# A change to a kernel

A Trainium2 kernel in raw Bass. Each change is traced through the code before it is run; then its result is given, and at the end why.

## The inputs

From the reference program:

~~~python
D_MODEL = 1024
BATCH = 1
SEQ = 256
DEPTH = 1
HEAD_DIM = 64
N_HEADS_DIL = 8
N_HEADS_MOBA = 8
N_HEADS_SELF = N_HEADS_DIL + N_HEADS_MOBA
DIL_WIDTH = N_HEADS_DIL * HEAD_DIM
MOBA_WIDTH = N_HEADS_MOBA * HEAD_DIM
MIX_WIDTH = DIL_WIDTH + MOBA_WIDTH
DILATION_PAIRS = ((128, 1), (512, 4), (2048, 16))
MOBA_BLOCK = 256
MOBA_TOPK = 3
MOBA_QCHUNK = 16
N_BUCKETS = 32
MAX_DISTANCE = 2048
N_MEM = 256
N_HEADS_MEM = 4
HEAD_DIM_MEM = D_MODEL // N_HEADS_MEM
D_FF = 2816
CONV_WIDTH = 3
EPS = 1e-6
NEG_INF = -1e30
DEPTH_2 = 2
GRID_W = 64
CTX_LEN = 256
N_Q_HEADS = 8
N_KV_HEADS = 2
GQA_GROUP = N_Q_HEADS // N_KV_HEADS
HEAD_DIM_2 = 128
ATTN_WIDTH = N_Q_HEADS * HEAD_DIM_2
KV_WIDTH = N_KV_HEADS * HEAD_DIM_2
ROPE_THETA = 10000.0
ROPE_FREQS = HEAD_DIM_2 // 4
Q_BLOCK = 128
ATTN_SCALE = 1.0 / math.sqrt(HEAD_DIM_2)
GMLP_WIDTH = D_MODEL
GMLP_GROUPS = 4
GMLP_GROUP_DIM = GMLP_WIDTH // GMLP_GROUPS
CHUNK = 128
CONV_WIDTH_2 = D_MODEL
CONV_KERNEL = 31
N_BRANCHES = 3
def setup_inputs(seed=0):
    out = dict(first_inputs(seed))
    for name, value in second_inputs(seed + 1).items():
        if name != "x":
            out[name + "_2"] = value
    return out
def setup_inputs(seed=0):
    import zlib
    import numpy as np
    out = dict(_drawn_inputs(seed))
    spreads = {}
    factors = {'g_out_dil': 4.975,
     'g_out_moba': 4.935,
     'g_cross': 8.0,
     'g_mem': 8.0,
     'g_ffn': 4.575,
     'conv_b': 6.783,
     'ctx_2': 2.95,
     'q_norm_g_2': 8.0,
     'k_norm_g_2': 8.0,
     'conv_b_2': 7.782,
     'conv_norm_b_2': 8.0}
    for name, (base, spread) in spreads.items():
        noise = np.random.default_rng([zlib.crc32(name.encode()), seed]).standard_normal(out[name].shape)
        drawn = base * np.exp(spread * noise) if base else spread * noise
        out[name] = __import__('jax').numpy.asarray(drawn.astype(out[name].dtype))
    for name, factor in factors.items():
        out[name] = (out[name] * factor).astype(out[name].dtype)
    return out
~~~

## The kernel

This version passes the check below. Parts that the changes do not touch are left out, as marked.

~~~python
import math
from contextlib import ExitStack
import numpy as np
import concourse.bass as bass
from concourse import mybir
F32 = mybir.dt.float32
F32R = mybir.dt.float32r
I32 = mybir.dt.int32
ALU = mybir.AluOpType
ACT = mybir.ActivationFunctionType
AX = mybir.AxisListType
P = 128
S = 256
D = 1024
KT = D // P
NQ = 4
NW = 512
# ... lines 18 to 26 left out
HD2, QH, KVH = 128, 8, 2
Q_OFF, K_OFF = 0, 1024
GU_OFF, GV_OFF, CG_OFF, GATE_OFF = 1536, 2560, 3584, 5632
# ... lines 30 to 32 left out
class Step:
    def __init__(self, kind, after=None, **args):
        self.kind, self.after = kind, after or {}
        self.of = args.get("of")
        self.l, self.s, self.h, self.g = args.get("l"), args.get("s"), args.get("h"), args.get("g")
        self.c, self.j, self.half = args.get("c"), args.get("j"), args.get("half")
        self.res, self.xn, self.src, self.dst = args.get("res"), args.get("xn"), args.get("src"), args.get("dst")
        self.slot, self.own, self.out = args.get("slot"), args.get("own"), args.get("out")
        self.scale, self.shift, self.imm, self.banks = (args.get(k) for k in ("scale", "shift", "imm", "banks"))
        self.ready, self.wait, self.tab, self.tk = (args.get(k) for k in ("ready", "wait", "tab", "tk"))
        self.rq, self.rk, self.gv, self.gu = (args.get(k) for k in ("rq", "rk", "gv", "gu"))
        self.job, self.taps, self.rb_free = (args.get(k) for k in ("job", "taps", "rb_free"))
# ... lines 45 to 70 left out
def make_plan():
    jobs = []
    def job(evac, w, n0, typ, slot, k0=0, nk=KT, n=NW, ready=None, **args):
        units = [[0, 1], [2, 3], [4, 5], [6, 7]] if nk == 8 else [[0, 1], [2, 3], [4], [5]]
        jb = Step("job", evac=evac, w=w, n0=n0, typ=typ, slot=slot, k0=k0, nk=nk, cols=n, units=units,
# ... lines 76 to 78 left out
    def put(jb, q, kind, **args):
        p = Step(kind, **args)
        jb.aux[q].append(p)
        return p
# ... lines 83 to 86 left out
    def transposed(jb, q, src, slot, ready, scale=None, shift=None, imm=1.0, banks=(0, 1, 2, 3)):
        return put(jb, q, "T", src=src, slot=slot, scale=scale, shift=shift, imm=imm, banks=banks,
# ... lines 89 to 91 left out
    def ada_job():
        a = ada[n_ada[0]]
        n_ada[0] += 1
        return job("ada", f"ada{a['l']}", a["c"] * NW, "C", None, l=a["l"], c=a["c"], ready={0: [("pp_c4", None, 0, 1)]})
# ... lines 96 to 106 left out
    j_qa = job("cp", "w_in", 0, "W", 0, ready=u, dst=("qT", 0))
    j_ka = job("cp", "w_in", 512, "W", 0, ready=u, dst=("qT", 1))
    j_va = job("cp", "w_in", 1024, "A", 0, ready=u, dst=("Yc", 0))
    j_va.after = {"act": [("pp_cols", None, 0, 1)]}
    j_qb = job("cp", "w_in", 1536, "W", 0, ready=u, dst=("RA", 0))
    j_qb.after = {"act": [("t_pe", t_m, 4, 4)]}
    j_kb = job("cp", "w_in", 2048, "W", 0, ready=u, dst=("RA", 1))
    j_vb = job("cp", "w_in", 2560, "A", 0, ready=u, dst=("Yc", 1))
    a3 = ada_job()
    um = quarters(t_m)
    j_km0 = job("cp", "w_kv", 0, "W", 1, ready=um, dst=("TT", 0))
    j_km1 = job("cp", "w_kv", 512, "W", 1, ready=um, dst=("TT", 1))
    a4 = ada_job()
    j_vm0 = job("cp", "w_kv", 1024, "A", 1, ready=um, dst=("cres", 0))
    j_vm0.after = {"act": [("pn_xn", st_m, 1, 1)]}
    j_vm1 = job("cp", "w_kv", 1536, "A", 1, ready=um, dst=("cres", 1))
    hosts = [j_qb, j_kb, j_vb, j_km0, j_km1, j_vm0, j_vm1]
    hosts = [j_qb, j_kb, j_vb, a3, j_km0, j_km1, j_vm0, j_vm1]
    srcs = {0: [("cp_done", j_va, 1, 1)], 1: [("cp_done", j_vb, 1, 1)]}
    last = None
    for g in range(8):
        h = hosts[g]
# ... lines 129 to 133 left out
    yn = put(a5, 0, "y_norm", slot=2)
    y_ready = {0: [("yn_lo", None, 0, 1)], 2: [("yn_lo", None, 0, 2)]}
    j_o0 = job("res", "w_out", 0, "A", 2, ready=y_ready, res="x")
    j_o1 = job("res", "w_out", 512, "A", 2, res="x")
    def cross_norm(col, jb, wait_job, q0=0, jt=None, qt=2, slot=0):
        st = put(jb, q0, "pn_stat", res="x", xn="RB",
                 after={"act": [("res_done", wait_job, 1, 1)], "dve": []})
        return transposed(jt or jb, qt, "RB", slot, [("pn_xn", st, 1, 1)], scale=("C1", col))
    a7, a8 = ada_job(), ada_job()
    t_c = cross_norm(24, a7, j_o1, jt=a8, qt=0)
    j_q0 = job("cp", "w_q", 0, "W", 0, ready=quarters(t_c), dst=("qT", 0))
    j_q1 = job("cp", "w_q", 512, "W", 0, dst=("qT", 1))
    mh = [ada_job() for _ in range(5)]
    mas = []
    for h in range(HEADS_MEM):
        m = put(mh[h], 0, "ma", h=h, slot=1, ready=[("cp_done", j_q1, 1, 1)])
        put(mh[h], 3, "maT", of=m)
        put(mh[h + 1], 1, "maV", of=m)
        mas.append(m)
    j_mo0 = job("res", "w_o", 0, "A", 1, ready={q: [("ma_lo", mas[q], 1, 1)] for q in range(4)}, res="x")
    j_mo1 = job("res", "w_o", 512, "A", 1, res="x")
    put(mh[4], 3, "ctx_load", after={"pool": [("ma_pv", mas[3], 1, 1)]})
    a14, a15 = ada_job(), ada_job()
    t_f = cross_norm(32, a14, j_mo1, jt=a15, qt=0)
    def gate_up(c):
        n = min(NW, FF1 - c * NW)
        slot = 1 + (c // 2) % 2
        gj = job("cgate", "w_gate", c * NW, "W", 0, n=n, ready=quarters(t_f), c=c)
        uj = job("up", "w_up", c * NW, "W", 0, n=n, c=c, out=slot)
        uj.gate = gj
        return uj
    def down(k, ups, nk):
        r = {0: [("up_lo", ups[0], 1, 1)], 2: [("up_lo", ups[1], 1, 1)]}
        return [job("res", "w_down", n * NW, "A", 1 + k % 2, k0=k * KT, nk=nk, ready=r, res="x") for n in range(2)]
    def mods(jb, jt, l, s):
        m = put(jb, 0, "modfin", l=l, s=s)
        put(jt, 0, "modT", of=m)
    ups = [gate_up(0), gate_up(1)]
    ada_job()
    ups += [gate_up(2), gate_up(3)]
    ada_job()
    mods(ups[2].gate, ups[2], 0, "c")
    mods(ups[3].gate, ups[3], 0, "x")
    d0 = down(0, ups[0:2], 8)
    ada_job()
    ups += [gate_up(c) for c in range(4, 6)]
    ada_job()
    d1 = down(1, ups[2:4], 8)
    d2 = down(2, ups[4:6], 6)
    def prenorm(jb, q, jt, qt, l, s, which, xn, slot, wait=(), po=None):
# ... lines 184 to 191 stand in the diff
        h_, a_, b_ = slots
        J = {}
        def add(name, *args, **kw):
            J[name] = job(*args, **kw)
            return J[name]
        ga0 = add("ga0", "glu_a", w, CG_OFF, "W", h_, half=0, ready=quarters(t_h))
        gg0 = add("gg0", "glu_g", w, CG_OFF + D, "W", h_, half=0, of=ga0)
        kv = add("kv", "kv", w, K_OFF, "A", h_, own=own)
        q0 = add("q0", "q", w, Q_OFF, "A", h_, c=0)
        q1 = add("q1", "q", w, Q_OFF + NW, "A", h_, c=1)
        ga1 = add("ga1", "glu_a", w, CG_OFF + NW, "W", h_, half=1)
        gg1 = add("gg1", "glu_g", w, CG_OFF + D + NW, "W", h_, half=1, of=ga1)
        gv = [add(f"gv{c}", "gelu", w, GV_OFF + c * NW, "A", h_, dst=("RA", c)) for c in range(2)]
        gu = [add(f"gu{c}", "gelu", w, GU_OFF + c * NW, "A", h_, dst=("RB", c)) for c in range(2)]
        gates, branches = [], []
        def pair(b, name, slot):
            for j in range(2):
                n = len(gates)
                gates.append(add(f"gate{n}", "gate", w, GATE_OFF + b * D + j * NW, "A", h_))
            for j in range(2):
                n = len(branches)
                branches.append(add(f"branch{n}", "branch", f"{name}{l}", j * NW, "A", slot, j=j, gate=gates[n], first=b == 0))
            return branches[-2:]
        ba, bg, co = pair(0, "attn", a_), pair(1, "gmlp", b_), pair(2, "conv", b_)
        wo = [job("ycp", f"out{l}", j * NW, "A", a_, j=j) for j in range(2)]
        if kvc:
            rkc = put(ga0, 0, "rk", of=kvc, s="c", tab=tab)
            tkc = put(ga0, 3, "tk", of=rkc, own=0)
            ga0.after = {"act": [("tk_pe", tkc, 1, 1)]}
        else:
            tab = put(gg0, 0, "tab", l=l, s=s)
        if s == "x":
            put(gg0, 0, "rope", tab=tab)
        put(gg1, 0, "gb", src=("gmlp_g", l))
        if (l, s) != (0, "x"):
            put(kv, 2, "wsT", l=l)
        kv.after = {"act": [("gl_o", gg0, 1, 1)]}
        rk = put(q0, 0, "rk", of=kv, s=s, tab=tab)
        q0.after = {"act": [("rk_done", rk, 1, 1)]}
# ... lines 231 to 267 stand in the diff
                for half, tap in ops[n * q // NQ:n * (q + 1) // NQ]:
                    put(J[name], q, "conv", half=half, l=l, of=cv0[half], taps=[tap])
            ops = ops[n:]
        lm = put(gates[4], 0, "ln_mu", l=l, rb_free=("t_pe", t_g, 4, 4))
        put(gates[4], 3, "ln_var", of=lm)
        lo = [put(gates[5], 1 + 2 * h, "ln_out", of=lm, l=l, slot=b_, half=h) for h in range(2)]
        co[0].ready = co[1].ready = {0: [("ln_lo", lo[0], 1, 1)], 2: [("ln_lo", lo[1], 1, 1)]}
        t1 = transposed(co[1], 2, "RA", a_, [("br_out", co[0], 1, 1)], imm=0.5, banks=(0, 1))
        t2 = transposed(wo[0], 1, "RA", a_, [("br_out", co[1], 1, 1)], imm=0.5, banks=(2, 3))
        wo[0].ready = {q: [lo_of(t1 if q < 2 else t2, q + 1)] for q in range(NQ)}
        wo[0].after = {"dve": [("ln_lo", lo[1], 1, 1)]}
        return J, co, wo, lo[1], t2
    def ffn(l, s, host, jt, wait, t2, slot):
        po = put(host, 0, "po", res=s, wait=wait)
        put(host, 0, "gb", src=("grow", l, s, 1))
        return prenorm(host, 0, jt, 0, l, s, 1, "RB", slot, po=po)
    def mlp_jobs(l, s, t, slots, f10=None):
        i_, o1, o2 = slots
        f1, f2 = [], []
        def up2(c):
            f1.append(f10 if f10 and c == 0 else job("relu2", f"ff1{l}", c * NW, "W", i_, c=c, out=(o1, o2)[(c // 2) % 2], ready=quarters(t)))
        def dn(k):
            rr = {0: [("r2_lo", f1[2 * k], 1, 1)], 2: [("r2_lo", f1[2 * k + 1], 1, 1)]}
            for n in range(2):
                f2.append(job("acc0" if k == 0 else "accy" if k == 3 else "acc", f"ff2{l}", n * NW, "A", (o1, o2)[k % 2], k0=k * KT, ready=rr, j=n))
                f2[-1].first_of, f2[-1].before = f2[n], f2[max(0, len(f2) - 3)]
        if f10:
            f10.ready = quarters(t)
        for step in (0, 1, 2, 3), "d0", (4, 5), "d1", (6, 7), "d2", "d3":
            if step[0] == "d":
                dn(int(step[1]))
            else:
                for c in step:
# ... lines 301 to 303 left out
    put(d2[1], 1, "gb", src=("g_final",))
    J, co, wo, lo, t2 = mixer(0, "c", t_next, (0, 1, 2))
    fin = Step("final", after={"act": [("res_done", d2[1], 1, 1)], "dve": [("res_done", d2[1], 1, 1)]})
# ... lines 307 to 323 left out
    kvc = job("kv", "win1", K_OFF, "A", 0, ready=quarters(t_c1), own=0)
    tab = put(f2[6], 0, "tab", l=1, s="x")
    po = put(kvc, 0, "po", res="x", wait=f2[-1])
    t_next = prenorm(kvc, 0, kvc, 0, 1, "x", 0, "RB", 1, po=po)
    J, co, wo, lo, t2 = mixer(1, "x", t_next, (1, 0, 2), tab, kvc)
    f10 = job("relu2", "ff11", 0, "W", 1, c=0, out=0)
# ... lines 330 to 333 left out
    frees = dict(cp="cp_done", q="q_cp", kv="kv_cp", res="res_done", gelu="ge_out", glu_a="gl_a", glu_g="gl_th",
# ... lines 335 to 337 left out
    def number(x, kind):
        x.n = count.get(kind, 0)
        count[kind] = x.n + 1
    def use(p, banks, after):
        p.bank_free = {b: bank[b] for b in banks if b in bank}
        for b in banks:
            bank[b] = after
    gb_reader, gb_count, conv_ops = None, 0, 0
    for jb in jobs + [None]:
        for p in ([x for q in jb.aux for x in q] if jb else tail):
            number(p, p.kind)
            k = p.kind
            if k == "gb":
                p.free, gb_count = gb_reader, gb_count + 1
            elif k in ("final", "gv_norm"):
                p.gb = gb_count
                gb_reader = {"final": ("fin_x", None, 0, 1), "gv_norm": ("gn_done", p, 1, 1)}[k]
            elif k == "T":
                p.bank_free = {b: bank[b] for b in p.banks if b in bank}
                for b in p.banks:
# ... lines 358 to 374 left out
            elif k == "maT":
                use(p, (1,), ("ma_pt", p.of, 1, 1))
            elif k == "maV":
# ... lines 378 to 380 left out
            elif k == "rq":
                if p.s == "x":
                    gb_reader = ("rq_done", p, 1, 1)
            elif k == "tq":
                use(p, p.banks, ("tq_cp", p, 1, 1))
            elif k == "tk":
                use(p, (2,), ("tk_cp", p, 1, 1))
            elif k == "at":
                use(p, (0, 1), ("at_p", p, 2, 2))
            elif k == "atT":
                use(p, (2, 3), ("at_pt", p.of, 1, 1))
            elif k == "atV":
# ... lines 393 to 397 left out
            elif k == "wsT":
                p.at_before, p.po_before = count.get("atT", 0), count.get("po", 0)
                use(p, (3,), ("ws_cp", p, 1, 1))
            elif k == "conv":
                conv_ops += 4 * len(p.taps)
            elif k == "ln_mu":
                p.conv_after = conv_ops
                use(p, (2,), ("ln_d", p, 1, 1))
            elif k == "ln_var":
                use(p, (3,), ("ln_n", p.of, 1, 1))
        if jb:
            number(jb, jb.evac)
            jb.po_before = count.get("po", 0)
            if jb.evac in ("ycp", "accy"):
                jb.gb, jb.y = gb_count, count.get("y", 0)
# ... lines 413 to 435 left out
def build(nc, A, out):
    jobs, tail = make_plan()
    with ExitStack() as ctx:
# ... lines 439 to 452 left out
        RA, RB = sb("RA", [P, 2 * D]), sb("RB", [P, 2 * D])
# ... lines 454 to 460 left out
        GB = sb("GB", [P, D])
        ident, ones = sb("ident", [P, P]), sb("ones", [P, P])
        C1, C2, CW = sb("C1", [P, P]), sb("C2", [P, 88]), sb("CW", [P, LAYERS, TAPS2 * KT])
        wsT = sb("wsT", [P, 4, P])
# ... lines 465 to 477 left out
        grow_dram = nc.dram_tensor("grow_dram", [LAYERS, 2, 2, D], F32)
        toep_dram = nc.dram_tensor("toep_dram", [HEADS1, 384], F32)
# ... lines 480 to 516 left out
        def t_step(p, b):
            if len(p.banks) == 4:
# ... lines 519 to 532 left out
        def _(pool):
            def load(dst, src, name):
                pool.dma_start(dst, src).then_inc(sem[name], 16)
# ... lines 536 to 571 left out
            def bias_load(g):
                src = bass.AP(tensor=toep_dram, offset=g * 4 * 384, ap=[[1, P], [384, 4], [1, S]])
                load(bias[:, g % 2], src, f"bias_in{g % 2}")
# ... lines 575 to 600 left out
            def gb(p):
                if p.free:
                    wait(pool, p.free)
                if p.src[0] == "g_final":
                    src = A["g_final"]
                elif p.src[0] == "gmlp_g":
                    src = A["gmlp_norm_g"][p.src[1]]
                else:
                    _, l, s, k = p.src
                    src = grow_dram.ap()[l, 1 if s == "c" else 0, k]
                load(GB[:], src.partition_broadcast(P), "gb_in")
            def tab(p):
# ... lines 613 to 623 left out
            stages = dict(wsT=ws_load, toep=toep, ba=ba, ctx_load=ctx_load, modfin=modfin, modT=mod_t, gb=gb, tab=tab)
            for jb in jobs:
                for q in range(NQ):
                    for p in jb.aux[q]:
                        if p.kind in stages:
                            stages[p.kind](p)
# ... lines 630 to 633 left out
        def _(pe):
# ... lines 635 to 655 left out
            def T(p):
                wait(pe, *p.after["pe"])
                src = rows(flat[p.src])
                for b in p.banks:
                    if b in p.bank_free:
                        wait(pe, p.bank_free[b])
                    for i in range(2):
                        for m in range(2):
                            t = nc.tensor.transpose(aps[:, b, i * S + m * P:i * S + m * P + P],
                                                    src[:, m, (2 * b + i) * P:(2 * b + i + 1) * P], ident[:])
# ... lines 666 to 694 left out
            def y_norm(p):
                pe.wait_ge(sem["ones_ready"], 1)
                for half in range(2):
                    pe.wait_ge(sem["yn_sq"], half + 1)
                    wait(pe, p.bank_free[2 + half])
                    sq = Pb[:, :, :].rearrange("p a b -> p (a b)") if half == 0 else PTb[:]
                    for k in range(4):
                        t = mm(aps[:, 2 + half, 0:S], ones[:], sq[:, k * S:(k + 1) * S], start=k == 0, stop=k == 3)
# ... lines 703 to 712 left out
            def maT(p):
# ... lines 714 to 720 left out
            def maV(p):
# ... lines 722 to 733 left out
            def tq(p):
# ... lines 735 to 738 left out
                for h in range(4):
                    for m in range(2):
                        t = nc.tensor.transpose(aps[:, p.banks[h // 2], (h % 2) * S + m * P:(h % 2) * S + m * P + P],
                                                q_[:, m, (4 * c + h) * P:(4 * c + h + 1) * P], ident[:])
                t.then_inc(sem["tq_pe"], 1)
            def tk(p):
# ... lines 745 to 752 left out
            def at(p):
                wait(pe, ev("tk_cp", p.tk), ev("tq_cp", p.rq))
                kv = p.h // (QH // KVH)
                for m in range(2):
                    wait(pe, p.bank_free[m])
                    q_ = qT[:, p.h * S + m * P:p.h * S + m * P + P]
                    if p.s == "x":
                        mm(aps[:, m, 0:S], q_, kvb[:, 0, kv * S:(kv + 1) * S], start=True, stop=True)
                        t = mm(aps[:, m, S:2 * S], q_, kvb[:, 2, kv * S:(kv + 1) * S], start=True, stop=True)
                    else:
                        t = mm(aps[:, m, 0:S], q_, kvb[:, p.own, kv * S:(kv + 1) * S], start=True, stop=True)
                    t.then_inc(sem["at_s"], 1)
            def atT(p):
# ... lines 766 to 773 left out
            def atV(p):
# ... lines 775 to 777 left out
                kv = a.h // (QH // KVH)
                srcs = [1, 3] if a.s == "x" else [a.own + 1]
                n = 2 * len(srcs)
                for kb in range(n):
                    v = kvb[:, srcs[kb // 2], (kb % 2) * S + kv * P:(kb % 2) * S + kv * P + P]
                    t = mm(aps[:, 2, 0:S], v, PTb[:, kb * S:(kb + 1) * S], start=kb == 0, stop=kb == n - 1)
                t.then_inc(sem["at_pv"], 1)
            def spatial(p):
                wait(pe, ev("gn_done", p.of))
                g_ = rows(RA)
                for g in range(4):
                    wait(pe, p.bank_free[g])
                    for m in range(2):
                        t = mm(aps[:, g, m * S:(m + 1) * S], wsT[:, g, :], g_[:, m, g * S:(g + 1) * S], start=True, stop=True)
# ... lines 792 to 798 left out
            def ln_sum(p, src, b):
                for k in range(KT):
                    t = mm(aps[:, b, 0:S], ones[:], src[:, k * S:(k + 1) * S], start=k == 0, stop=k == KT - 1)
                return t
            def ln_mu(p):
# ... lines 804 to 806 left out
            def ln_var(p):
# ... lines 808 to 810 left out
            stages = dict(pp_c=pp_c, pp=pp, toep=toep, T=T, ba=ba, baT=baT, baV=baV, y_norm=y_norm, ma=ma, maT=maT, maV=maV,
                          modT=mod_t, tq=tq, tk=tk, at=at, atT=atT, atV=atV, spatial=spatial, wsT=ws_t,
                          ln_mu=ln_mu, ln_var=ln_var)
            def unit(jb, q):
# ... lines 815 to 820 left out
                for i, k in enumerate(ks):
# ... lines 822 to 825 left out
                    elif jb.typ == "A":
                        for m in range(2):
                            om = o[:, m * NW:(m + 1) * NW]
                            ah, al = ohi[:, jb.slot, k, m * P:(m + 1) * P], olo[:, jb.slot, k, m * P:(m + 1) * P]
# ... lines 830 to 832 left out
                    else:
                        for n in range(jb.cols // P):
                            on = o[:, n * S:(n + 1) * S]
                            wh, wl = whi[:, q, i, n * P:(n + 1) * P], wlo[:, q, i, n * P:(n + 1) * P]
                            mm(on, wh, ohi[:, jb.slot, k, :], start=first and n % 2 == 0, stop=False, skip_group_check=True)
                            mm(on, wh, olo[:, jb.slot, k, :], start=False, stop=False, skip_group_check=True)
                            t = mm(on, wl, ohi[:, jb.slot, k, :], start=False, stop=last, skip_group_check=True)
                t.then_inc(used[q], 1)
            for jb in jobs:
                for q in range(NQ):
                    for p in jb.aux[q]:
                        if p.kind in stages:
                            stages[p.kind](p)
                    unit(jb, q)
        @block.scalar
        def _(act):
# ... lines 849 to 854 left out
            def squares(src, junk, line, name):
                for m in range(2):
                    A_(junk[:, m, :], src[:, m, :], ACT.Square, accum_out=st[:, line, m:m + 1]).then_inc(sem[name], 1)
# ... lines 858 to 864 left out
            def final(p):
                wait(act, *p.after["act"])
                squares(rows(res["x"]), rows(RB), 4, "fin_ss")
            def T(p):
                if p.scale:
                    wait(act, ("pp_cols", None, 0, 1) if p.scale[0] == "C1" else ("mf_c", None, 0, MODS[p.scale[1:3]] + 1))
                for b in p.banks:
                    wait(act, ev("t_pe", p, 4, b + 1))
                    if p.scale:
                        for i in range(2):
                            k = 2 * b + i
                            t = A_(ohi[:, p.slot, k, :], aps[:, b, i * S:(i + 1) * S], ACT.Identity,
                                   scale=column(p.scale, k), bias=column(p.shift, k) if p.shift else 0.0)
                    else:
                        t = A_(ohi[:, p.slot, 2 * b:2 * b + 2, :], tiles(bank(b), 2), ACT.Copy, scale=p.imm)
# ... lines 880 to 901 left out
            def y_norm(p):
                act.wait_ge(sem["ba_y"], 8)
                for half, sq in ((0, Pb[:, :, :].rearrange("p a b -> p (a b)")), (1, PTb[:])):
                    A_(sq, RB[:, half * 4 * S:(half + 1) * 4 * S], ACT.Square).then_inc(sem["yn_sq"], 1)
                for half in range(2):
                    act.wait_ge(sem["yn_y"], half + 1)
                    A_(ohi[:, p.slot, 4 * half:4 * half + 4, :], tiles(RB[:, half * 4 * S:(half + 1) * 4 * S], 4),
# ... lines 909 to 918 left out
            def maT(p):
# ... lines 920 to 923 left out
            def maV(p):
                wait(act, ev("ma_pv", p.of))
                A_(ohi[:, p.of.slot, 2 * p.of.h:2 * p.of.h + 2, :], tiles(bank(2), 2), ACT.Copy).then_inc(sem["ma_hi"], 1)
            def wsT_(p):
                act.wait_ge(sem["ws_pe"], p.n + 1)
                A_(wsT[:, :, :], tiles(bank(3), 4), ACT.Copy).then_inc(sem["ws_cp"], 1)
            def tq(p):
                wait(act, ev("tq_pe", p))
                c = p.of.of.c
                A_(qT[:, c * 4 * S:(c + 1) * 4 * S], aps[:, p.banks[0]:p.banks[0] + 2, :].rearrange("p a b -> p (a b)"),
                   ACT.Copy).then_inc(sem["tq_cp"], 1)
            def tk(p):
                wait(act, ev("tk_pe", p))
                A_(kvb[:, p.own, :], bank(2), ACT.Copy).then_inc(sem["tk_cp"], 1)
            def atE(p):
                p = p.of
                d0 = (p.n % 2) * 8
                nk = 2 * S if p.s == "x" else S
                wait(act, ev("at_nb", p))
                if p.n:
                    act.wait_ge(sem["at_tp"], p.n)
                for m in range(2):
                    u = (p.h // 4) * 8 + m * 4 + p.h % 4
                    A_(Pb[:, m, 0:nk], aps[:, m, 0:nk], ACT.Exp, scale=st[:, 3, u:u + 1],
                       bias=den[:, d0 + 2 + m:d0 + 3 + m], accum_out=den[:, d0 + 4 + m:d0 + 5 + m]).then_inc(sem["at_p"], 1)
            def atS(p):
                p = p.of
                d0 = (p.n % 2) * 8
                nk = 2 * S if p.s == "x" else S
                wait(act, ev("at_r", p), ev("at_p", p, 2, 2))
                for m in range(2):
                    t = A_(Pb[:, m, 0:nk], Pb[:, m, 0:nk], ACT.Identity, scale=den[:, d0 + 6 + m:d0 + 7 + m], bias=0.0)
                t.then_inc(sem["at_pn"], 1)
            def atT(p):
                nk = 4 * S if p.of.s == "x" else 2 * S
                wait(act, ev("at_tp", p.of))
                if p.n:
                    act.wait_ge(sem["at_pv"], p.n)
                A_(PTb[:, 0:nk], aps[:, 2:4, :].rearrange("p a b -> p (a b)")[:, 0:nk], ACT.Copy).then_inc(sem["at_pt"], 1)
# ... lines 963 to 969 stand in the diff
                wait(act, ev("gl_o", p.job))
                for k in range(4 * p.half, 4 * p.half + 4):
                    t = A_(Yc[:, k * S:(k + 1) * S], GLP[:, k, 0:S], ACT.Identity, scale=CW[:, p.l, k:k + 1],
                           bias=C2[:, 44 * p.l + 32 + k:44 * p.l + 33 + k])
                t.then_inc(sem["cv_first"], 1)
            def ln_mu(p):
                wait(act, ev("ln_d", p), p.rb_free)
                A_(RB[:], Yc[:], ACT.Square).then_inc(sem["ln_sq"], 1)
            def ln_out(p):
                wait(act, ev("ln_n", p.of))
                half = slice(p.half * 4 * S, (p.half + 1) * 4 * S)
                for k in range(4 * p.half, 4 * p.half + 4):
                    y = Yc[:, k * S:(k + 1) * S]
                    t = A_(y, y, ACT.Identity, scale=C2[:, 44 * p.l + 16 + k:44 * p.l + 17 + k],
                           bias=C2[:, 44 * p.l + 24 + k:44 * p.l + 25 + k])
                link(t)
                A_(RB[:, half], Yc[:, half], ACT.Tanh, scale=0.5).then_inc(sem["ln_th"], 1)
                wait(act, ev("ln_r", p))
# ... lines 988 to 994 stand in the diff
                if name == "cres":
                    t = A_(vm[:, :, c * NW:(c + 1) * NW], tiles(g, 2), ACT.Copy)
                elif name == "TT":
                    t = A_(TT[:, c, :], g, ACT.Copy)
                else:
                    t = A_(flat[name][:, c * 2 * NW:(c + 1) * 2 * NW], g, ACT.Copy)
                t.then_inc(sem["cp_done"], 1)
            def q_rows(jb, g):
                A_(rows(RA)[:, :, jb.c * NW:(jb.c + 1) * NW], tiles(g, 2), ACT.Copy)
                A_(TT[:, 0, :], g, ACT.Square).then_inc(sem["q_cp"], 1)
            def kv_rows(jb, g):
                gt = tiles(g, 2)
                A_(tiles(AB[:, 0:2 * S], 2), gt[:, :, 0:S], ACT.Copy)
                A_(tiles(kvb[:, jb.own + 1, :], 2), gt[:, :, S:2 * S], ACT.Copy)
                A_(tiles(AB[:, 2 * S:4 * S], 2), gt[:, :, 0:S], ACT.Square).then_inc(sem["kv_cp"], 1)
            def gelu(jb, g):
                link(A_(TT[:, 0, :], g, ACT.Square))
                A_(TT[:, 0, :], TT[:, 0, :], ACT.Copy, scale=GELU_A * GELU_B, bias=GELU_A).then_inc(sem["ge_sq"], 1)
            def gelu_tanh(jb, g):
                wait(act, ev("ge_z", jb))
                A_(TT[:, 1, :], TT[:, 0, :], ACT.Tanh).then_inc(sem["ge_t"], 1)
            def glu_a(jb, g):
                A_(AB[:], g, ACT.Copy).then_inc(sem["gl_a"], 1)
            def glu_g(jb, g):
                A_(TT[:, 1, :], g, ACT.Tanh, scale=0.5).then_inc(sem["gl_th"], 1)
            def gate(jb, g):
                A_(AB[:] if jb.n % 2 == 0 else TT[:, 1, :], g, ACT.Tanh, scale=0.5).then_inc(sem["ga_th"], 1)
            def relu2(jb, g):
                t_ = TT[:, jb.n % 2, :]
                if jb.n:
                    act.wait_ge(sem["r2_lo"], jb.n - 1) if jb.n > 1 else None
                A_(t_, g, ACT.Relu).then_inc(sem["r2_relu"], 1)
# ... lines 1027 to 1033 left out
            def sum_squares(jb, src):
                for m in range(2):
                    A_(Pb[:, m, :], src[:, m, :], ACT.Square,
# ... lines 1037 to 1063 left out
            evacs = dict(cp=cp, q=q_rows, kv=kv_rows, gelu=gelu, glu_a=glu_a, glu_g=glu_g, gate=gate, relu2=relu2, acc0=acc0,
# ... lines 1065 to 1073 left out
            for jb in jobs + [None]:
# ... lines 1075 to 1077 left out
                for q in range(NQ):
                    for p in jb.aux[q]:
                        if p.kind in stages:
                            stages[p.kind](p)
# ... lines 1082 to 1091 left out
        def _(dve):
# ... lines 1093 to 1126 left out
            def final(p):
# ... lines 1128 to 1130 left out
                dve.wait_ge(sem["gb_in"], 16 * p.gb)
# ... lines 1132 to 1145 left out
            def T(p):
                if p.scale:
                    wait(dve, ("pp_cols", None, 0, 1) if p.scale[0] == "C1" else ("mf_c", None, 0, MODS[p.scale[1:3]] + 1))
                for b in p.banks:
                    wait(dve, ev("t_hi", p, 4, b + 1))
                    o = olo[:, p.slot, 2 * b:2 * b + 2, :]
                    if p.shift:
# ... lines 1153 to 1157 left out
                        t = tt(o, tiles(bank(b), 2), f32(ohi[:, p.slot, 2 * b:2 * b + 2, :]), ALU.subtract)
                    elif p.scale:
                        for i in range(2):
                            k = 2 * b + i
                            t = stt(olo[:, p.slot, k, :], aps[:, b, i * S:(i + 1) * S], column(p.scale, k),
                                    f32(ohi[:, p.slot, k, :]), ALU.mult, ALU.subtract)
                    else:
                        t = stt(o, tiles(bank(b), 2), p.imm, f32(ohi[:, p.slot, 2 * b:2 * b + 2, :]), ALU.mult, ALU.subtract)
# ... lines 1166 to 1209 left out
            def y_norm(p):
                rs, x, t_ = GB[:, 0:S], GB[:, S:2 * S], GB[:, 2 * S:3 * S]
                for half in range(2):
                    dve.wait_ge(sem["yn_ss"], half + 1)
                    link(ts(x, aps[:, 2 + half, 0:S], 2.0, EPS, ALU.mult, ALU.add))
                    rsqrt(rs, x, t_)
                    for k in range(4 * half, 4 * half + 4):
# ... lines 1217 to 1219 left out
                for half in range(2):
                    dve.wait_ge(sem["yn_hi"], half + 1)
                    k = slice(4 * half, 4 * half + 4)
                    tt(olo[:, p.slot, k, :], tiles(RB[:, half * 4 * S:(half + 1) * 4 * S], 4), f32(ohi[:, p.slot, k, :]),
# ... lines 1224 to 1234 left out
            def maV(p):
                wait(dve, ev("ma_hi", p.of))
                k = slice(2 * p.of.h, 2 * p.of.h + 2)
                tt(olo[:, p.of.slot, k, :], tiles(bank(2), 2), f32(ohi[:, p.of.slot, k, :]),
# ... lines 1239 to 1253 left out
            def rope(p):
                wait(dve, p.free)
                dve.wait_ge(sem["gqk_in"], 32 * (p.tab.n + 1))
# ... lines 1257 to 1285 left out
            def rq(p):
                c = p.of.c
                wait(dve, ev("q_cp", p.of))
                dve.wait_ge(sem["gqk_in"], 32 * (p.tab.n + 1))
# ... lines 1290 to 1293 left out
                turn(x, 4, 0, p, tiles(TT[:, 0, :], 2), tiles(TT[:, 1, :], 2)).then_inc(sem["rq_done"], 1)
            def rk(p):
                wait(dve, ev("kv_cp", p.of))
                dve.wait_ge(sem["gqk_in"], 32 * (p.tab.n + 1))
# ... lines 1298 to 1304 left out
            def at(p):
# ... lines 1306 to 1311 left out
            def atR(p):
# ... lines 1313 to 1316 left out
            def atL(p):
                wait(dve, ev("at_hi", p.of))
                tt(olo[:, p.of.slot, p.of.h, :], aps[:, 2, 0:S], f32(ohi[:, p.of.slot, p.of.h, :]),
                   ALU.subtract).then_inc(sem["at_lo"], 1)
            def gv_norm(p):
                wait(dve, ev("gn_ss", p, 2, 2))
                w = rms(6, 2, 0.25 / D, 0.5)
                dve.wait_ge(sem["gb_in"], 16 * p.gb)
                x = rows(RA)
                for m in range(2):
                    t = stt(x[:, m, :], x[:, m, :], w[:, m:m + 1], GB[:], ALU.mult, ALU.mult)
                t.then_inc(sem["gn_done"], 1)
            def spatial(p):
                wait(dve, ev("ge_out", p.gu[1]))
                x = rows(RB)
                for g in range(4):
                    wait(dve, ev("sp_pe", p, 4, g + 1))
                    xg = x[:, :, g * S:(g + 1) * S]
                    t = stt(xg, tiles(bank(g), 2), C2[:, 44 * p.l + 40 + g:44 * p.l + 41 + g], xg, ALU.add, ALU.mult)
                t.then_inc(sem["sp_done"], 1)
            def conv(p):
                for tap in p.taps:
                    for i in range(4):
                        k = 4 * p.half + i
                        y, x = Yc[:, k * S:(k + 1) * S], GLP[:, k, tap:tap + S]
                        if tap == 1:
                            wait(dve, ev("cv_first", p.of))
                        else:
                            dve.wait_ge(sem["cv_done"], conv_ops[0] - 3)
                        stt(y, x, CW[:, p.l, tap * KT + k:tap * KT + k + 1], y, ALU.mult, ALU.add).then_inc(sem["cv_done"], 1)
                        conv_ops[0] += 1
            def ln_mu(p):
                wait(dve, ev("ln_mean", p))
                y = tiles(Yc[:], KT)
                tt(y, y, aps[:, 2, 0:S].unsqueeze(1).to_broadcast([P, KT, S]), ALU.subtract).then_inc(sem["ln_d"], 1)
            def ln_var(p):
                wait(dve, ev("ln_vs", p))
                x, r, t_ = PTb[:, 0:S], PTb[:, S:2 * S], PTb[:, 2 * S:3 * S]
                link(ts(x, aps[:, 3, 0:S], EPS, None, ALU.add))
                rsqrt(r, x, t_)
                y = tiles(Yc[:], KT)
                tt(y, y, r.unsqueeze(1).to_broadcast([P, KT, S]), ALU.mult).then_inc(sem["ln_n"], 1)
            def ln_out(p):
                half, ks = slice(p.half * 4 * S, (p.half + 1) * 4 * S), slice(4 * p.half, 4 * p.half + 4)
                wait(dve, ev("ln_th", p))
                stt(RB[:, half], RB[:, half], 1.0, Yc[:, half], ALU.add, ALU.mult).then_inc(sem["ln_r"], 1)
                wait(dve, ev("ln_hi", p))
                stt(olo[:, p.slot, ks, :], tiles(RB[:, half], 4), 0.5, f32(ohi[:, p.slot, ks, :]), ALU.mult,
# ... lines 1365 to 1371 stand in the diff
                if jb.n:
                    dve.wait_ge(sem["res_done"], jb.n)
                tt(x, x, tiles(g, 2), ALU.add).then_inc(sem["res_done"], 1)
            def gelu(jb, g):
                t0 = TT[:, 0, :]
                wait(dve, ev("ge_sq", jb))
                tt(t0, t0, g, ALU.mult).then_inc(sem["ge_z"], 1)
            def gelu_out(jb, g):
                wait(dve, ev("ge_t", jb))
                stt(rows(flat[jb.dst[0]])[:, :, jb.dst[1] * NW:(jb.dst[1] + 1) * NW], tiles(TT[:, 1, :], 2), 1.0, tiles(g, 2),
                    ALU.add, ALU.mult).then_inc(sem["ge_out"], 1)
            def glu_g(jb, g):
                wait(dve, ev("gl_th", jb), ev("gl_a", jb.of))
                stt(GLP[:, 4 * jb.half:4 * jb.half + 4, PAD2:PAD2 + S], tiles(TT[:, 1, :], 4), 1.0, tiles(AB[:], 4), ALU.add,
                    ALU.mult).then_inc(sem["gl_o"], 1)
            def branch(jb, g):
                dve.wait_ge(used[NQ - 1], jb.i + 1)
                wait(dve, ev("ga_th", jb.gate))
                gt = tiles(AB[:] if jb.gate.n % 2 == 0 else TT[:, 1, :], 2)
                x = rows(RA)[:, :, jb.j * NW:(jb.j + 1) * NW]
                if jb.first:
                    stt(x, gt, 1.0, tiles(g, 2), ALU.add, ALU.mult).then_inc(sem["br_out"], 1)
                else:
                    link(stt(tiles(TT[:, 0, :], 2), gt, 1.0, tiles(g, 2), ALU.add, ALU.mult))
                    dve.wait_ge(sem["br_out"], jb.n)
                    tt(x, x, tiles(TT[:, 0, :], 2), ALU.add).then_inc(sem["br_out"], 1)
            def relu2(jb, g):
                t_ = TT[:, jb.n % 2, :]
                wait(dve, ev("r2_relu", jb))
                tt(t_, t_, t_, ALU.mult).then_inc(sem["r2_sq"], 1)
            def relu2_lo(jb, g):
                t_ = TT[:, jb.n % 2, :]
# ... lines 1404 to 1413 left out
            def gain(jb, src):
                j = slice(jb.j * NW, (jb.j + 1) * NW)
                dve.wait_ge(sem["gb_in"], 16 * jb.gb)
                for m in range(2):
                    dve.wait_ge(sem["y_sq"], 2 * jb.y + m + 1)
                    t = tt(rows(RB)[:, m, j], src[:, m, :], GB[:, j], ALU.mult)
# ... lines 1420 to 1442 left out
                            link(t)
                t.then_inc(sem["cg_v"], 1)
            def cgate_silu(jb, g):
                n = jb.cols // P
                wait(dve, ev("cg_t", jb), ev("cg_v", jb))
                stt(AB[:, 0:n * S], TT[:, 1, 0:n * S], 1.0, Yc[:, 0:n * S], ALU.add, ALU.mult).then_inc(sem["cg_s"], 1)
            def up(jb, g):
                n = jb.cols // P
                dve.wait_ge(used[NQ - 1], jb.i + 1)
                wait(dve, ev("cg_s", jb.gate))
                t0 = TT[:, 0, 0:n * S]
                tt(t0, AB[:, 0:n * S], g[:, 0:n * S], ALU.mult).then_inc(sem["up_mul"], 1)
            def up_lo(jb, g):
                n = jb.cols // P
                t0 = TT[:, 0, 0:n * S]
                wait(dve, ev("up_hi", jb), ev("up_mul", jb))
                k = (jb.c % 2) * 4
                stt(olo[:, jb.out, k:k + n, :], tiles(t0, n), 0.5, f32(ohi[:, jb.out, k:k + n, :]), ALU.mult,
                    ALU.subtract).then_inc(sem["up_lo"], 1)
            evacs = dict(res=res_add, gelu=gelu, branch=branch, relu2=relu2, acc=acc, accy=accy, ycp=ycp, cgate=cgate, up=up)
            second = dict(gelu=gelu_out, relu2=relu2_lo, cgate=cgate_silu, up=up_lo, glu_g=glu_g)
            def split(jb, q):
                dve.wait_ge(hi_done[q], jb.i + 1)
                tt(part(wlo, jb, q), part(raw, jb, q), f32(part(whi, jb, q)), ALU.subtract).then_inc(lo_done[q], 1)
            link(nc.vector.memset(GLP[:, :, :].rearrange("p a b -> p (a b)"), 0.0))
            link(nc.vector.memset(MF[:, :, :].rearrange("p a b -> p (a b)"), 1.0))
            for q in range(NQ):
                split(jobs[0], q)
            for jb in jobs + [None]:
                if jb is None:
                    po(tail[0])
                    break
# ... lines 1475 to 1481 stand in the diff
                        evacs[jb.evac](jb, psum_job(jb))
                    if nxt:
                        split(nxt, q)
# ... lines 1485 to 1492 stand in the diff
          "w_attn_o_2", "gmlp_norm_g_2", "gmlp_ws_2", "gmlp_bs_2", "w_gmlp_o_2", "conv_w_2", "conv_b_2", "conv_norm_g_2",
          "conv_norm_b_2", "w_conv_o_2", "w_out_2", "ffn_pre_g_2", "ffn_post_g_2", "w_ff1_2", "w_ff2_2"]
def views(t):
    A = {k: t[k] for k in ("rel_bias", "g_final", "onehot", "mask", "cos2", "sinpm")}
    for k in ("x", "mem", "w_in", "g_mix", "g_out_dil", "g_out_moba", "w_out", "g_cross", "g_mem", "g_ffn", "w_gate", "w_up",
              "conv_w", "conv_b", "w_down"):
        A[k] = t[k][0]
    A["w_q"], A["w_kv"], A["w_o"] = t["w_q_mem"][0], t["w_kv_mem"][0], t["w_o_mem"][0]
    A["c"], A["ctx"], A["c_ctx"] = t["c_2"], t["ctx_2"][0], t["c_ctx_2"]
    for k in ("ada_b", "mix_pre_g", "mix_post_g", "q_norm_g", "k_norm_g", "gmlp_norm_g", "gmlp_ws", "gmlp_bs", "conv_norm_g",
              "conv_norm_b", "ffn_pre_g", "ffn_post_g"):
        A[k] = t[k + "_2"]
    A["conv_w_2"], A["conv_b_2"] = t["conv_w_2"], t["conv_b_2"]
    for l in range(LAYERS):
        for k, name in (("ada", "ada_w_2"), ("win", "w_in_2"), ("attn", "w_attn_o_2"), ("gmlp", "w_gmlp_o_2"),
                        ("conv", "w_conv_o_2"), ("out", "w_out_2"), ("ff1", "w_ff1_2"), ("ff2", "w_ff2_2")):
            A[f"{k}{l}"] = t[name][l]
    return A
def kernel(**inputs):
    import concourse.bacc as bacc
    from concourse.bass_utils import run_bass_kernel_spmd
    nc = bacc.Bacc("TRN2", target_bir_lowering=False, num_devices=1)
    arrays = {k: np.ascontiguousarray(inputs[k]) for k in FIRST + SECOND}
    arrays["onehot"], arrays["mask"] = toeplitz_constants()
    arrays["cos2"], arrays["sinpm"] = rope_constants()
    t = {k: nc.dram_tensor(k, a.shape, mybir.dt.from_np(a.dtype), kind="ExternalInput").ap() for k, a in arrays.items()}
    out = nc.dram_tensor("out", (1, S, D), F32, kind="ExternalOutput").ap()
    build(nc, views(t), out)
    return run_bass_kernel_spmd(nc, [arrays], core_ids=[0]).results[0]["out"]
~~~

## The check

Each version is built for the chip and then run in the instruction-level simulator with its race detector on. The run must end, and the outputs must be finite and agree with the reference within bounds. A version can fail by a data race, a semaphore race, a deadlock, NaN or inf, wrong values, a read of memory that it has not written, or a refusal by the build. The simulator fills memory that was never written with NaN and refuses most reads of bytes that still belong to an earlier tile.

## Change 1, to the kernel above

~~~diff
--- before.py
+++ after.py
@@ -184,8 +184,8 @@
         st = put(jb, q, "pn_stat", res=s, xn=xn, after={"act": wait, "dve": wait}, po=po)
         return transposed(jt, qt, xn, slot, [("pn_xn", st, 1, 1)], scale=("gs", l, s, which), shift=("sh", l, s, which))
     CONV_NAMES = ["kv", "q0", "q1", "ga1", "gg1", "gv0", "gv1", "gu0", "gu1", "gate0", "gate1", "branch0", "branch1", "gate2",
-                  "gate3", "branch2"]
-    CONV_AT = {"x": [3, 1, 1, 2, 2, 3, 3, 1, 2, 5, 5, 5, 6, 7, 7, 7], "c": [3, 2, 1, 2, 2, 2, 2, 1, 2, 4, 5, 6, 7, 7, 7, 7]}
+                  "gate3", "branch2", "branch3"]
+    CONV_AT = {"x": [2, 2, 1, 3, 0, 3, 3, 0, 3, 4, 4, 5, 5, 7, 7, 7, 4], "c": [3, 2, 1, 2, 0, 2, 2, 0, 2, 3, 4, 6, 7, 7, 7, 7, 5]}
     def mixer(l, s, t_h, slots, tab=None, kvc=None):
         w = f"win{l}"
         own = 2 if s == "x" else 0
@@ -231,37 +231,44 @@
         tk = put(q1, 0, "tk", of=rk, own=own)
         rq0 = put(q1, 0, "rq", of=q0, s=s, tab=tab)
         q1.after = {"act": [("rq_done", rq0, 1, 1)]}
-        tq0 = put(q1, 3, "tq", of=rq0, banks=(0, 1))
-        rq1 = put(ga1, 3, "rq", of=q1, s=s, tab=tab)
+        tq0 = put(ga1, 0, "tq", of=rq0, banks=(0, 1))
+        rq1 = put(gg1, 0, "rq", of=q1, s=s, tab=tab)
         ga1.after = {"act": [("tk_pe", tk, 1, 1)]}
         gg1.after = {"act": [("rq_done", rq1, 1, 1)]}
         hosts = [ga1, gg1, gv[0], gv[1], gu[0], gu[1], gates[0], gates[1], ba[0]]
         at, tq = [], [tq0]
         for h in range(QH + 1):
+            t, e = (0, 1) if h > 1 else (1, 2)
+            if h == 1:
+                put(hosts[h], 0, "atR", of=at[0])
+                put(hosts[h], 0, "atS", of=at[0])
+            if h < QH:
+                p = put(hosts[h], 0 if h else 2, "at", h=h, s=s, own=own, l=l, slot=a_, tk=tk, rq=tq[h // 4])
             if h:
-                put(hosts[h], 0, "atT", of=at[h - 1])
-                put(hosts[h], 1, "atV", of=at[h - 1])
+                put(hosts[h], t, "atT", of=at[h - 1])
+                put(hosts[h], e, "atV", of=at[h - 1])
                 put(hosts[h], 2 if h < QH else 1, "atH", of=at[h - 1])
-                put(hosts[h], 2 if h < QH else 1, "atL", of=at[h - 1])
+                put(hosts[h], (3 if h == 1 else 2) if h < QH else 1, "atL", of=at[h - 1])
             if h < QH:
-                p = put(hosts[h], 0, "at", h=h, s=s, own=own, l=l, slot=a_, tk=tk, rq=tq[h // 4])
-                put(hosts[h], 1, "atE", of=p)
-                put(hosts[h], 2, "atR", of=p)
-                put(hosts[h], 3, "atS", of=p)
+                put(hosts[h], e if h else 3, "atE", of=p)
+                if h:
+                    put(hosts[h], 2 if h > 1 else 3, "atR", of=p)
+                    put(hosts[h], 3, "atS", of=p)
                 at.append(p)
             if h == 2:
                 tq.append(put(gv[0], 3, "tq", of=rq1, banks=(0, 1)))
         ba[0].ready = ba[1].ready = {q: [("at_lo", at[2 * q + 1], 1, 1)] for q in range(NQ)}
         for c in range(2):
             gv[c].after = {"dve": [("tq_pe", tq[c], 1, 1)]}
-        gvn = put(gu[0], 3, "gv_norm", gv=gv)
+        put(gu[0], 0, "gv_sq", gv=gv)
+        gvn = put(gu[0], 1, "gv_norm")
         put(gu[1], 0, "gb", src=("grow", l, s, 0))
         sp = put(ba[0], 3, "spatial", l=l, of=gvn, gu=gu)
         ba[0].after = {"dve": [("sp_done", sp, 1, 1)]}
         t_g = transposed(ba[1], 2, "RB", b_, [("sp_done", sp, 1, 1)], imm=0.5)
         bg[0].ready = bg[1].ready = quarters(t_g)
         gates[0].after = {"act": [("gl_o", gg1, 1, 1)]}
-        cv0 = [put(kv, 0, "conv0", half=0, l=l, job=gg0), put(gv[0], 0, "conv0", half=1, l=l, job=gg1)]
+        cv0 = [put(kv, 1, "conv0", half=0, l=l, job=gg0), put(gv[1], 2, "conv0", half=1, l=l, job=gg1)]
         ops = [(half, tap) for half in range(2) for tap in range(1, TAPS2)]
         for name, n in zip(CONV_NAMES, CONV_AT[s]):
             for q in range(NQ):
@@ -963,7 +970,7 @@
             def atH(p):
                 wait(act, ev("at_pv", p.of))
                 A_(ohi[:, p.of.slot, p.of.h, :], aps[:, 2, 0:S], ACT.Copy).then_inc(sem["at_hi"], 1)
-            def gv_norm(p):
+            def gv_sq(p):
                 wait(act, ev("ge_out", p.gv[1]))
                 squares(rows(RA), rows(RB), 6, "gn_ss")
             def conv0(p):
@@ -988,7 +995,7 @@
                 A_(ohi[:, p.slot, 4 * p.half:4 * p.half + 4, :], tiles(RB[:, half], 4), ACT.Copy,
                    scale=0.5).then_inc(sem["ln_hi"], 1)
             stages = dict(pn_stat=pn_stat, final=final, T=T, pp_c=pp_c, ba=ba, baT=baT, baV=baV, y_norm=y_norm, ma=ma,
-                          maT=maT, maV=maV, wsT=wsT_, tq=tq, tk=tk, atE=atE, atS=atS, atT=atT, atH=atH, gv_norm=gv_norm,
+                          maT=maT, maV=maV, wsT=wsT_, tq=tq, tk=tk, atE=atE, atS=atS, atT=atT, atH=atH, gv_sq=gv_sq,
                           conv0=conv0, ln_mu=ln_mu, ln_out=ln_out)
             def cp(jb, g):
                 name, c = jb.dst
@@ -1365,7 +1372,8 @@
                     ALU.subtract).then_inc(sem["ln_lo"], 1)
             stages = dict(pn_stat=pn_stat, final=final, po=po, T=T, pp_c=pp_c, pp=pp, toep=toep, ba=ba, y_norm=y_norm, ma=ma,
                           maV=maV, modfin=modfin, modT=mod_t, rope=rope, rq=rq, rk=rk, at=at, atR=atR, atL=atL, gv_norm=gv_norm, spatial=spatial,
-                          ln_mu=ln_mu, ln_var=ln_var, ln_out=ln_out)
+                          conv=conv, ln_mu=ln_mu, ln_var=ln_var, ln_out=ln_out)
+            LATE = ("conv", "rq", "rk", "gv_norm", "final")
             def res_add(jb, g):
                 dve.wait_ge(used[NQ - 1], jb.i + 1)
                 x = rows(res[jb.res])[:, :, jb.n0:jb.n0 + NW]
@@ -1475,7 +1483,7 @@
                 nxt = jobs[jb.i + 1] if jb.i + 1 < len(jobs) else None
                 for q in range(NQ):
                     for p in jb.aux[q]:
-                        if p.kind in stages:
+                        if p.kind in stages and p.kind not in LATE:
                             stages[p.kind](p)
                     if q == NQ - 1 and jb.evac in evacs:
                         wait(dve, *jb.after.get("dve", []))
@@ -1485,8 +1493,8 @@
                     if q == NQ - 1 and jb.evac in second:
                         second[jb.evac](jb, psum_job(jb))
                     for p in jb.aux[q]:
-                        if p.kind == "conv":
-                            conv(p)
+                        if p.kind in LATE:
+                            stages[p.kind](p)
 FIRST = ["x", "mem", "w_in", "g_mix", "g_out_dil", "g_out_moba", "w_out", "rel_bias", "g_cross", "g_mem", "w_q_mem", "w_kv_mem",
          "w_o_mem", "g_ffn", "w_gate", "w_up", "conv_w", "conv_b", "w_down", "g_final"]
 SECOND = ["c_2", "ctx_2", "c_ctx_2", "ada_w_2", "ada_b_2", "mix_pre_g_2", "mix_post_g_2", "w_in_2", "q_norm_g_2", "k_norm_g_2",
~~~

### Trace

**Step 1. Inventory, in diff order.**
- `CONV_NAMES` gains `branch3`; both `CONV_AT` lists get new counts.
- `tq0` moves from `q1` quarter 3 to `ga1` quarter 0. `rq1` moves from `ga1` quarter 3 to `gg1` quarter 0 (RA, TT, st, `rq_done`).
- Attention head loop: `at`, `atE`, `atR`, `atS`, `atT`, `atV`, `atL` get new quarters (banks 0 to 3, Pb, PTb, den, `at_*`).
- `gv_norm` splits into `gv_sq` (ScalarE, `gu[0]` quarter 0) and `gv_norm` (VectorE, quarter 1), using RA, RB, GB, `gn_ss`.
- `conv0` moves: half 0 to `kv` quarter 1, half 1 to `gv[1]` quarter 2 (Yc, `cv_first`).
- ScalarE function and stage table are renamed to `gv_sq`.
- VectorE: `LATE = ("conv", "rq", "rk", "gv_norm", "final")` stages run after the split and `second`.

**Step 2. Convolution counts.** There are 2 × 30 = 60 ops. x: 2+2+1+3+0+3+3+0+3+4+4+5+5+7+7+7+4 = 60. c: 3+2+1+2+0+2+2+0+2+3+4+6+7+7+7+7+5 = 60. `branch3` precedes `gates[4]`, where `ln_mu` takes `p.conv_after = conv_ops`. No op is dropped.

**Step 3. Does tap 1 meet its `cv_first`?** For n=2 in `kv`, the slices are 0:0, 0:1, 1:1, 1:2, so tap 1 sits in quarter 1. For n=3 quarter 1 again holds 0:1. ScalarE issues `conv0` in `kv` quarter 1 after `ev("gl_o", p.job)` of `gg0`, an earlier job. Half 1 begins at op 30. In x, the ops through `gate1` are 25 and through `branch0` 30, so it starts in `branch1`; in c it starts in `gate1`/`branch0`. Both are after `gv1` quarter 2. Closed by `wait(dve, ev("cv_first", p.of))`.

**Step 4. Head 0 by hand.** `ga1`: quarter 0 `tq0`, quarter 2 `at(0)`, quarter 3 `atE(0)`. `gg1` quarter 0 list: `gb`, `rq1`, `atR(0)`, `atS(0)`, `at(1)`. Then quarter 1 `atT(0)`; quarter 2 `atV(0)`, `atH(0)`, `atE(1)`; quarter 3 `atL(0)`, `atR(1)`, `atS(1)`.
PE `at(1)` needs banks 0 and 1 free, which is `at_p` of head 0 from `ga1` quarter 3. `atT(0)` follows ScalarE's `atS(0)`, which needs VectorE's `atR(0)`, in the same quarter. `atE(1)` rewrites Pb after `act.wait_ge(sem["at_tp"], p.n)`, raised by PE in quarter 1. No cycle appears.

**Step 5. Heads 4 and 8.** `tq[1]` is in `gv[0]` quarter 3, reusing banks 0 and 1 after `at(2)`'s exponentials in quarter 1. `at(4)` in `gu[0]` comes later. Head 7 finishes in `ba[0]`: `atT` quarter 0, `atV`/`atH`/`atL` quarter 1. The relevant `at_lo` events feed the branch job's `ready`; quarter 3 needs head 7's, produced in quarter 1. Whether a quarter's ready wait precedes the printed stages cannot be read from the left-out lines, but that host placement matches the old one for these stages.

**Step 6. Does LATE `rq`/`rk` starve a waiter?** `rk` in `q0` quarter 0 runs after the quarter's split; ScalarE's `q0` evacuation waits on it at quarter 3. `rq0` in `q1` quarter 0 serves the `q1` evacuation likewise. `tq0` in `ga1` needs `rq0`, already past. `rq1` in `gg1` quarter 0 precedes the TT write of `glu_g`, which waits for `rq_done`. Here these orders are satisfiable.

**Step 7. `gv_sq` and RB.** `gv_sq` waits for `ge_out` of `gv[1]`, then squares RA into RB, incrementing `gn_ss` twice. `gv_norm` waits for both before `gu[0]`'s `gelu_out` writes RB on the same VectorE queue in quarter 3, so that write follows the squares. In the plan, `gv_norm` sets `gb_reader` to `gn_done`; the next `gb` is in `gu[1]`, and picks that up. Names match: `put(gu[0], 0, "gv_sq", gv=gv)` and `p.gv[1]`.

**Step 8. Who still guards GB around the moved `rq1`?** The plan says
`elif k == "rq": if p.s == "x": gb_reader = ("rq_done", p, 1, 1)`.
So in an x mixer the `rq` stage counts as a user of GB, whose next overwriter must wait for it. The overwriter is `put(gg1, 0, "gb", src=("gmlp_g", l))`, with
`p.free, gb_count = gb_reader, gb_count + 1`.
The numbering walks each job's `aux` lists in order.
Before: `rq1` was in `ga1` quarter 3, one job ahead of `gg1`. The walk met rq0, rq1, gb, so `free` was rq1's `rq_done`.
After: `put(gg1, 0, "gb", ...)` executes earlier in `mixer` than `rq1 = put(gg1, 0, "rq", ...)`, and `put` appends. The list for `gg1` quarter 0 is gb, rq1, and so on. The walk meets rq0, gb, rq1, so `free` is `rq_done` of rq0.

**Step 9. Is there another line ordering the load after rq1?** The pool's `gb` does `if p.free: wait(pool, p.free)` and then `load(GB[:], ...)`. In the first x mixer, rq_done reaches rq0's count during job `q1`. rq1 first needs `ev("q_cp", p.of)` of `q1`, whose evacuation itself waits for `rq_done` of rq0 and comes at the end of `q1`. VectorE then takes rq1 in `gg1`, later still because it is LATE. Nothing in the printed `rq` waits for `gb_in`, and the pool's loop has no printed wait on a later VectorE event between these. The gain DMA can land before or during rq1's use of GB.

**Step 10. Does rq1 really touch GB?** The body is partly left out (`turn` and four lines). The explicit x-only reader record exists only to hold off GB's next writer; it would have no purpose if `rq` left GB alone. The c mixer does not set it, so the fault first appears at `mixer(0, "x")`, and again in layer 1.

**Step 11. Weighing.** The race follows from list order and exists on every schedule: a DMA write to GB unordered with VectorE's use. The values would probably be wrong too, since the gain may overwrite rope data before rq1, but the race detector is on and an unordered pair is what it reports. No cycle was found in the attention moves. The forecast is a data race on GB between the `gmlp_g` load and `rq1`.

Verdict before the run: it fails with a data race (chance of passing: 8 in 100).

### Result

The version failed with a data race.

~~~text
RaceCondition: Single-core race (core 0)
READ(GB) without proper synchronization with prior op WRITE(GB) that updates gb_in to 80, but this READ only waited on gb_in >= 64. The prior op is SDMA packets on SWDGE queue 0 (qPoolDynamic) engines 0,1,2,3,4,5,6,7,8,9,10,11,12,13,14,15 (#85 on engine 0).
Prior Instruction I-1641 :  PL DMACopy wait:S[rq_done]>=3 out=[dt.float32@GB_set:[[1024, 128], [1, 1024]]] in=[dt.float32@gmlp_norm_g_2_set:[[0, 128], [1, 1024]]] queue=qPoolDynamic mode=Copy oob_is_err=True cce_op=AluOpType.bypass single_packet=False ant_dge_precooked=False  update:S[gb_in]+=16
Current Instruction I-21257 : DVE TensorTensor out=[dt.float32@TT_set:[[2048, 128], [1, 512]]] in=[dt.float32@RA_set+512:[[2048, 128], [1, 512]], dt.float32@GB_set:[[1024, 128], [0, 4], [1, 128]]] op=AluOpType.mult 
~~~

## Trying a fix

Step 8 found it. The DMACopy of `gmlp_norm_g_2`, which brings `gb_in` to 80, waits for `rq_done` >= 3, which is rq0; the TensorTensor reading GB into TT belongs to rq1, whose count is 4. The load must follow rq1 in list order; quarter 1 supplies that.

~~~diff
--- before.py
+++ after.py
@@ -223,5 +223,5 @@
         if s == "x":
             put(gg0, 0, "rope", tab=tab)
-        put(gg1, 0, "gb", src=("gmlp_g", l))
+        put(gg1, 1, "gb", src=("gmlp_g", l))
         if (l, s) != (0, "x"):
             put(kv, 2, "wsT", l=l)
~~~

The walk now meets rq1 before `gb`, so `p.free` becomes rq1's `rq_done` in both x mixers. `gv_norm` comes later, so its `gb_in` count is unchanged. The remaining risk is a second fault in the x mixers, hidden until now, in the moved attention or norm stages. Chance of passing: 77 in 100.

The patched version passed the check.

The pass confirms that the new place orders the load behind rq1 in the simulator's run; the patched version was not run on a chip. The patch cures the fault. All moves of the change stay, and the wait on rq1's event is the one GB needs. It gives up only the gain load's earlier place in `gg1`, in the c mixer as well. No other printed place calls for mending.

## Why change 1 failed

The deciding rule is the plan's own: a `gb` load waits only for the last GB reader numbered before it, so a stage that still reads GB's earlier contents but is numbered after the load goes unguarded.

A chip would be exposed too: the Trainium skill's page "Trainium Architecture — The Big Picture" says engines synchronize only through semaphores, and none holds this DMA behind rq1's read. If it lands first, rq1 multiplies by the `gmlp_norm_g_2` gain instead of GB's earlier contents (not run).

The trace in hindsight. Step 8 decided it, with step 9 finding no other printed wait that orders the load.

Step 3 is false in one place: "in c it starts in `gate1`/`branch0`". The c counts total 21 through `gate1` and 27 through `branch0`, so op 30 (counted from 0) falls in `branch1`, as in x. The conclusion there stands, since that is still after `gv[1]` quarter 2.

Step 10 inferred rq1's use of GB from the reader record, because the body is partly left out. The message settles that: a VectorE TensorTensor reads GB. Step 5 left the ready-wait order open; the patched version keeps that placement and passed.

To carry over. When a stage moves to another job or quarter in a plan whose waits come from a numbering walk, check whether it still comes before the next overwriter of each buffer it reads, counting the order of `put` calls within one quarter's list.
